# A change to a kernel

A Trainium2 kernel in raw Bass. Each change is traced through the code before it is run; then its result is given, and at the end why.

## The inputs

From the reference program:

~~~python
D_MODEL = 1024
BATCH = 1
SEQ = 256
DEPTH = 2
DEC_BATCH = 8
DEC_SEQ = 16
PAST_LEN = 256
CHUNK = 64
N_HEADS = 16
HEAD_DIM = D_MODEL // N_HEADS
D_FF = 2816
CONV_K = 31
N_A = DEPTH // 2
N_B = DEPTH - N_A
N_SUB = 3
ALPHA = float((2 * DEPTH) ** 0.25)
BETA = float((8 * DEPTH) ** -0.25)
Q_BLOCK = 128
LN_EPS = 1e-5
kernel_name = 'yoco_conformer_fox_stream_step'
_drawn_inputs = setup_inputs
def setup_inputs(seed: int = 0) -> dict:
    key = jax.random.key(seed)
    ks = jax.random.split(key, 40)
    n = lambda i, shape, s: jax.random.normal(ks[i], shape, jnp.float32) * s
    D = D_MODEL
    return {
        'x_prompt': n(0, (BATCH, SEQ, D), 1.0),
        'x_sample': n(1, (DEC_BATCH, DEC_SEQ, D), 1.0),
        'cache_conv': n(2, (N_A, DEC_BATCH, CONV_K - 1, D), 0.5),
        'cache_k': n(3, (DEC_BATCH, PAST_LEN, N_HEADS, HEAD_DIM), 1.0),
        'cache_v': n(4, (DEC_BATCH, PAST_LEN, N_HEADS, HEAD_DIM), BETA),
        'cache_logf': jax.nn.log_sigmoid(3.0 + n(5, (DEC_BATCH, PAST_LEN, N_HEADS), 1.0)),
        'c_prompt': n(6, (BATCH, D), 1.0),
        'c_sample': n(7, (DEC_BATCH, D), 1.0),
        'w_ada': n(8, (DEPTH, D, N_SUB * 3 * D), 0.1 * D ** -0.5),
        'b_ada': n(9, (DEPTH, N_SUB * 3 * D), 0.01),
        'ln_g': 1.0 + n(10, (DEPTH, N_SUB, D), 0.01),
        'ln_b': n(11, (DEPTH, N_SUB, D), 0.01),
        'ffn_w_gate': n(12, (DEPTH, 2, D, D_FF), D ** -0.5),
        'ffn_w_up': n(13, (DEPTH, 2, D, D_FF), D ** -0.5),
        'ffn_w_down': n(14, (DEPTH, 2, D_FF, D), BETA * D_FF ** -0.5),
        'pw1_w': n(15, (N_A, D, 2 * D), D ** -0.5),
        'pw1_b': n(16, (N_A, 2 * D), 0.01),
        'dw_w': n(17, (N_A, CONV_K, D), CONV_K ** -0.5),
        'dw_b': n(18, (N_A, D), 0.01),
        'conv_ln_g': 1.0 + n(19, (N_A, D), 0.01),
        'conv_ln_b': n(20, (N_A, D), 0.01),
        'pw2_w': n(21, (N_A, D, D), BETA * D ** -0.5),
        'pw2_b': n(22, (N_A, D), 0.01),
        'w_ada_kv': n(23, (D, 2 * D), 0.1 * D ** -0.5),
        'b_ada_kv': n(24, (2 * D,), 0.01),
        'w_k': n(25, (D, D), D ** -0.5),
        'w_v': n(26, (D, D), BETA * D ** -0.5),
        'w_f': n(27, (D, N_HEADS), D ** -0.5),
        'b_f': jnp.linspace(1.0, 6.0, N_HEADS, dtype=jnp.float32) + n(28, (N_HEADS,), 0.01),
        'w_q': n(29, (N_B, D, D), D ** -0.5),
        'w_o': n(30, (N_B, D, D), BETA * D ** -0.5),
    }
def setup_inputs(seed=0):
    import zlib
    import numpy as np
    out = dict(_drawn_inputs(seed))
    spreads = {}
    factors = {'cache_logf': 8.0,
     'b_ada': 3.721,
     'pw1_b': 5.351,
     'dw_b': 8.0,
     'conv_ln_g': 8.0,
     'conv_ln_b': 8.0,
     'pw2_b': 7.823,
     'b_ada_kv': 3.964}
    for name, (base, spread) in spreads.items():
        noise = np.random.default_rng([zlib.crc32(name.encode()), seed]).standard_normal(out[name].shape)
        drawn = base * np.exp(spread * noise) if base else spread * noise
        out[name] = __import__('jax').numpy.asarray(drawn.astype(out[name].dtype))
    for name, factor in factors.items():
        out[name] = (out[name] * factor).astype(out[name].dtype)
    return out
~~~

## The kernel

This version passes the check below. Parts that the changes do not touch are left out, as marked.

~~~python
from contextlib import ExitStack
import numpy as np
import concourse.bass as bass
from concourse import mybir
F32 = mybir.dt.float32
F32R = mybir.dt.float32r
ALU = mybir.AluOpType
ACT = mybir.ActivationFunctionType
AX = mybir.AxisListType
P = 128
D = 1024
KT = D // P
SEQ = 256
DB, DS = 8, 16
T = SEQ + DB * DS
FF = 2816
FT = FF // P
PAST = 256
H, HD = 16, 64
# ... lines 20 to 22 left out
UROW = HIST + SEQ + DB * (HIST + DS)
UW = UROW + 2
UR = UROW - 2
NG = 1 + DB
# ... lines 27 to 29 left out
RING = 4
DOWN_K = ((0, 8), (8, 7), (15, 7))
FFN_UNITS = 2 * FT + 3 * KT
NK = PAST + DS
# ... lines 34 to 38 left out
U_K = U_FFN1 + FFN_UNITS
U_V = U_K + KT
U_FFN2 = U_V + KT
# ... lines 42 to 65 left out
C_ID, C_ONES, C_SEL9, C_SELH, C_MP, C_MS, C_ONE = 0, 128, 256, 265, 521, 649, 665
N_CONST = 793
def build_program(nc, W, ADA, par_d, con_d, x_d, c_d, conv_d, cw_d, kt_d, v_d, lf_d, wf_d,
                  y_o, kT_o, v_o, lf_o, conv_o, ncp_d, ncs_d):
    with ExitStack() as ctx:
        place = [(nc.sbuf_base + 31) // 32 * 32]
        def at(name, shape, offset, dt=F32):
            return nc.alloc_sbuf_tensor_at(name, shape, dt, offset=offset)
        def sb(name, shape, dt=F32):
            n = int(np.prod(shape[1:])) * 4
            o = place[0]
            place[0] += (n + 31) // 32 * 32
            return at(name, shape, o, dt)
        def sem(name):
            return ctx.enter_context(nc.semaphore(name))
        xa = sb("xa", [P, KT, T])
        z = sb("z", [P, KT, T])
        hH = sb("hH", [P, KT, T], F32R)
        hL = sb("hL", [P, KT, T], F32R)
        raw = sb("raw", [P, RING, UNIT])
        wH = sb("wH", [P, RING, UNIT], F32R)
        wL = sb("wL", [P, RING, UNIT], F32R)
        araw = sb("araw", [P, 2, 4, 256])
        hid = place[0]
        hidH = sb("hidH", [P, FT, T], F32R)
        hidL = sb("hidL", [P, FT, T], F32R)
        BLK = KT * T * 4
        land = at("land", [P, FIRST_CHUNKS, 2, 4, 256], hid)
        h32 = at("h32", [P, KT, T], hid + 3 * BLK)
        uF = at("uF", [P, KT, UW], hid)
        taps4 = at("taps4", [P, 2, QUADS, P], hid + 4 * KT * UW)
        conv_in = at("conv_in", [P, KT, DB, HIST], hid + 4 * BLK)
        u4 = at("u4", [P, 2, 4, UW], hid + 3 * BLK)
        conv_st = at("conv_st", [P, KT, HIST * NG], hid + 3 * BLK + 32 * UW)
        assert 4 * KT * UW + 8 * QUADS * P <= 3 * BLK
        assert 3 * BLK + 32 * UW + 4 * KT * HIST * NG <= 2 * FT * T * 4
        kvH = at("kvH", [P, KT, T], hid, F32R)
        kvL = at("kvL", [P, KT, T], hid + BLK, F32R)
        kv32 = at("kv32", [P, KT, T], hid + 2 * BLK)
        kF = at("kF", [P, KT, T], hid + 3 * BLK)
        vS = at("vS", [P, 3, D], hid + 4 * BLK)
# ... lines 107 to 112 stand in the diff
        lf_e = at("lf_e", [H, T], hL_off + 8 * T)
        lf_g = at("lf_g", [H, T], hL_off + 12 * T)
        lf_n = at("lf_n", [H, T], hL_off + 16 * T)
        q32 = at("q32", [P, KT, T], hid)
        o = hid + BLK
        qP = at("qP", [P, 2, 2, SEQ], o)
        VP = at("VP", [P, 2, 2, P], o + 4096)
        KP = at("KP", [P, 2, SEQ], o + 6144)
        knS = at("knS", [P, 2, KT, DS], o + 8192)
        Kn = at("Kn", [P, KT, DB * DS], o + 12288)
        KTb = at("KTb", [P, 2, KT, PAST], o + 16384)
        Vb = at("Vb", [P, 2, 2, D], o + 32768)
        o += 49152
        prS = at("prS", [P, 4, 512], hH_off)
        PT = at("PT", [P, 2, 512], hH_off + 8192)
# ... lines 128 to 134 stand in the diff
        wf = sb("wf", [P, KT, H])
        Am = sb("Am", [P, 2, KT, NG])
        Bm = sb("Bm", [P, 2, KT, NG])
        Gm = sb("Gm", [P, 2, KT, NG])
        gA = sb("gA", [P, 7 * KT])
        bA = sb("bA", [P, 7 * KT])
        sg = sb("sg", [P, 2, T])
        tmp = sb("tmp", [P, 2, T])
        epS = sb("epS", [P, 2, DB * DS])
        zs = sb("zs", [P, T])
        rstd = sb("rstd", [P, T])
        mS = sb("mS", [P, T])
        msq = sb("msq", [P, T])
        cS = sb("cS", [P, T])
# ... lines 149 to 163 stand in the diff
        MEAN, VAR, ADB = bank[6], bank[4], bank[7]
        def pcol(name, c=0, n=1):
            a = PAR[name][0]
            return par[:, bass.ds(a + c, n)]
        par_in, wf_in, con_in, x_in, c_in, convc_in, lf_in, conv_out = (sem(n) for n in (
            "par_in", "wf_in", "con_in", "x_in", "c_in", "convc_in", "lf_in", "conv_out"))
        land_in = [sem(f"land_in{i}") for i in range(FIRST_CHUNKS)]
        w_in = [sem(f"w_in{i}") for i in range(RING)]
        w_hi = sem("w_hi")
        w_lo = sem("w_lo")
        w_used = sem("w_used")
        a_in = [sem(f"a_in{i}") for i in range(2)]
        a_mm, a_ev, a_tr, a_mod = (sem(n) for n in ("a_mm", "a_ev", "a_tr", "a_mod"))
        cact_ok, init_dve, init_pool = sem("cact_ok"), sem("init_dve"), sem("init_pool")
        z_ready = sem("z_ready")
        c_mm, cs_done, xc_done, xcp_done, y0_done = (sem(n) for n in (
            "c_mm", "cs_done", "xc_done", "xcp_done", "y0_done"))
        sq_done, sqs_done, ys_done, mean_ok, var_ok, msq_done = (sem(n) for n in (
            "sq_done", "sqs_done", "ys_done", "mean_ok", "var_ok", "msq_done"))
        ms_done, sd_done = sem("ms_done"), sem("sd_done")
        vr_done, rs_done, zc_done, zn_done = (sem(n) for n in (
            "vr_done", "rs_done", "zc_done", "zn_done"))
        ab0_done, ab_done, hp_done, hs1_done, hs_done, hh_done, hl_done, xa_done = (sem(n) for n in (
            "ab0_done", "ab_done", "hp_done", "hs1_done", "hs_done", "hh_done", "hl_done", "xa_done"))
        sm_done = sem("sm_done")
        gm_done = sem("gm_done")
        ep1_done = sem("ep1_done")
        sg_done = [sem(f"sg_done{i}") for i in range(4)]
        prod = [sem(f"prod{i}") for i in range(4)]
        hidh = [sem(f"hidh{i}") for i in range(4)]
        hidl = [sem(f"hidl{i}") for i in range(4)]
        hist_ok, sig_done, u_done, cv_mm, convst_ok = (sem(n) for n in (
            "hist_ok", "sig_done", "u_done", "cv_mm", "convst_ok"))
        taps_in = [sem(f"taps_in{i}") for i in range(2)]
        u4_in = [sem(f"u4_in{i}") for i in range(2)]
# ... lines 199 to 204 stand in the diff
        kp_in, vp_in, sk_in, sv_in = ([sem(f"{n}{i}") for i in range(2)] for n in ("kp_in", "vp_in", "sk_in", "sv_in"))
        om_done, o_mm = sem("om_done"), sem("o_mm")
        s_mm, nm_done, p_done, ri_done, pn_done, t_mm, pt_done, pv_mm, o_done = (sem(n) for n in (
            "s_mm", "nm_done", "p_done", "ri_done", "pn_done", "t_mm", "pt_done", "pv_mm", "o_done"))
        y_done = sem("y_done")
        GATE_VEC = [V_L0 + 2, V_L0 + 5, V_L0 + 8, V_L1 + 2, V_L1 + 5, V_L1 + 8]
        MODS = [(-1, 0, V_L0, False), (0, 1, V_L0 + 3, False), (2, 2, V_L0 + 6, False),
                (3, 3, V_KV, True), (3, 3, V_L1, False), (4, 4, V_L1 + 3, False), (5, 5, V_L1 + 6, False)]
# ... lines 213 to 220 left out
        def streams(ap):
            return ap.rearrange("p k (b t) -> p k b t", b=DB)
# ... lines 223 to 230 left out
        def width(kind, j):
            return P * (1 + j % 2) if kind == "p" else NK
        def window(ap, q):
            return (ap[:, q:q + SEQ],
                    ap[:, HIST + SEQ:UROW].rearrange("p (b t) -> p b t", b=DB)[:, :, q:q + DS])
        def over_tokens(ap, k):
            return ap.unsqueeze(3).to_broadcast([P, k, DB, DS])
# ... lines 238 to 243 left out
        def _(sp):
# ... lines 245 to 248 left out
            def w_units(n, count, wait=True):
                for j in range(count):
                    w_unit(n + j, j % RING, wait)
# ... lines 252 to 255 left out
            def ffn(fi):
                u, (c, na, nd) = FFN_U[fi], FFN_ADA[fi]
                if fi not in (0, 2):
                    w_units(u, RING)
                with sp.Fori(0, na) as i:
                    ada_chunk(c + i)
                    w_units(u + RING + RING * i, RING)
                if na < 11:
                    with sp.Fori(na, 11) as i:
                        w_units(u + RING + RING * i, RING)
                if nd:
                    with sp.Fori(0, 2) as i:
                        for dd in range(4):
                            ada_chunk(c + na + 4 * i + dd)
                            for j in range(3):
                                w_unit(u + 48 + 12 * i + 3 * dd + j, (3 * dd + j) % RING)
                else:
                    with sp.Fori(0, 5) as i:
# ... lines 274 to 280 stand in the diff
                if p == 1:
                    sp.dma_start(z[:], x_d).then_inc(x_in, 16)
                    w_units(U_FFN0, RING, wait=False)
            ffn(0)
            sp.dma_start(wf[:], wf_d).then_inc(wf_in, 16)
            sp.wait_ge(mean_ok, 1)
            sp.dma_start(conv_in[:], conv_d).then_inc(convc_in, 16)
            def conv_tile(d):
# ... lines 289 to 296 left out
            for i in range(4):
                w_units(U_PW1 + RING + RING * i, RING)
                for d in (2 * i - 1, 2 * i):
                    if d >= 0:
                        conv_tile(d)
            w_units(U_PW2 + RING, RING)
            conv_tile(KT - 1)
            sp.wait_ge(convst_ok, 1)
# ... lines 305 to 316 stand in the diff
            sp.dma_start(v_o.rearrange("(t p) n -> p t n", p=P), vS[:]).then_inc(kv_out, 16)
# ... lines 318 to 336 stand in the diff
            def next_k(b, s):
                sp.wait_ge(s_mm, JP + 2 * b - 2)
                stream_k(b, s)
            def next_v(b, s):
                sp.wait_ge(pv_mm, JP + 2 * b - 2)
                stream_v(b, s)
            for s in range(2):
                prompt_k(s, s)
                prompt_v(s, s)
            sp.dma_start(Kn[:], kT_o[:, :, SEQ:T]).then_inc(kn_in, 16)
            w_units(U_O, RING)
# ... lines 348 to 370 left out
            w_units(U_O + RING, RING)
# ... lines 372 to 378 left out
        def _(pool):
            g = nc.gpsimd
            g.memset(qbd[:], 0.0).then_inc(init_pool, 1)
            def center(n, q):
# ... lines 383 to 385 left out
                if q == 0:
                    g.tensor_tensor(z[:, 0, :], z[:, 0, :], cS[:], ALU.subtract).then_inc(y0_done, 1)
                else:
                    ks = slice(2 * q, 2 * q + 2)
                    g.tensor_tensor(xa[:, ks, :], xa[:, ks, :], cS[:].unsqueeze(1).to_broadcast([P, 2, T]),
                                    ALU.subtract).then_inc(xcp_done, 1)
            def add_tile(n, k):
                pool.wait_ge(z_ready, 2 + KT * n + k + 1)
                if k == 2:
                    g.tensor_tensor(zs[:], z[:, 1, :], z[:, 2, :], ALU.add).then_inc(ys_done, 1)
                elif k > 2:
                    pool.wait_ge(ys_done, 5 * n + k - 2)
                    g.tensor_tensor(zs[:], zs[:], z[:, k, :], ALU.add).then_inc(ys_done, 1)
            def add_square(n, k):
                pool.wait_ge(sq_done, KT * n + k + 1)
                if k == 1:
                    g.tensor_tensor(sqs[:], sqb[:, 0], sqb[:, 1], ALU.add).then_inc(sqs_done, 1)
                else:
                    pool.wait_ge(sqs_done, 6 * n + k - 1)
                    g.tensor_tensor(sqs[:], sqs[:], sqb[:, k % 2], ALU.add).then_inc(sqs_done, 1)
# ... lines 406 to 411 left out
            def modulate(mi):
# ... lines 413 to 416 left out
                for k0, nk in PARTS:
# ... lines 418 to 425 left out
                    g.tensor_tensor(dd, streams(z[:, ks, SEQ:T]),
                                    over_tokens(Am[:, mi % 2, ks, 1:NG], nk), ALU.mult).then_inc(hs1_done, nk)
                    pool.wait_ge(hs1_done, KT * mi + k0 + nk)
                    g.tensor_tensor(dd, dd, over_tokens(Bm[:, mi % 2, ks, 1:NG], nk), ALU.add)\
# ... lines 430 to 442 left out
            for k in range(KT):
                op = g.tensor_copy(uF[:, k, HIST + SEQ:UROW].rearrange("p (b t) -> p b t", b=DB)[:, :, 0:HIST],
# ... lines 445 to 452 left out
            for k in range(KT):
                g.tensor_copy(conv_st[:, k, 0:HIST], uF[:, k, SEQ:SEQ + HIST])
                op = g.tensor_copy(conv_st[:, k, HIST:].rearrange("p (b t) -> p b t", b=DB),
                                   uF[:, k, HIST + SEQ:UROW].rearrange("p (b t) -> p b t", b=DB)[:, :, DS:DS + HIST])
# ... lines 457 to 459 left out
            residual(2)
            sums(3)
            modulate(3)
            pool.wait_ge(f_mm, 1)
            pool.wait_ge(hl_done, 8 * M_KV + 8)
            modulate(4)
            residual(3)
            sums(4)
# ... lines 468 to 478 stand in the diff
                    rows = slice(HD * hh, HD * hh + HD)
                    g.tensor_copy(qbd[rows, s, :, DS * hh:DS * hh + DS], q32[rows, :, bass.ds(SEQ + DS * b, DS)])\
                        .then_inc(qbd_done, 1)
                    pool.wait_ge(qbd_done, 3 * b + hh + 2)
            g.memset(qP[:], 0.0).then_inc(init_pool, 1)
            pool.wait_ge(init_pool, 2)
            for s in range(2):
                pool.wait_ge(q_done, s + 1)
                pair_q(s, s)
# ... lines 488 to 504 left out
        def _(act):
            a = nc.scalar
            def refill(n, slot, wait_used=True):
# ... lines 508 to 510 left out
                a.activation(wH[:, slot, :], raw[:, slot, :], ACT.Copy).then_inc(w_hi, 1)
            def landed(n, slot):
                return 4 * n - 4 * slot + 16
            def ada_evac(c, bank=ADB):
                act.wait_ge(a_mm, c + 1)
                a.activation(adaS[:], bank[:, 0:256], ACT.Copy).then_inc(a_ev, 1)
            def ada_mods(c, bank=ADB, place=None):
                act.wait_ge(a_tr, (c if place is None else place) + 1)
                for j in range(2):
                    op = a.activation(mods[:, 2 * c + j, :], bank[:, 256 + 16 * j:256 + 16 * j + NG], ACT.Identity,
                                      bias=pcol("b_ada", 2 * c + j))
                op.then_inc(a_mod, 1)
            def shift(n):
                act.wait_ge(c_mm, n + 1)
                a.activation(cS[:], MEAN[:, 0:T], ACT.Copy, scale=float(KT)).then_inc(cs_done, 1)
            def square(n, k):
# ... lines 527 to 532 left out
                a.activation(sqb[:, k % 2], z[:, k, :], ACT.Square).then_inc(sq_done, 1)
            def mean_square(n, following=None):
                act.wait_ge(mean_ok, n + 1)
                a.activation(mS[:], MEAN[:, 0:T], ACT.Copy).then_inc(ms_done, 1)
                act.wait_ge(ms_done, n + 1)
                a.activation(msq[:], mS[:], ACT.Square).then_inc(msq_done, 1)
                act.wait_ge(vr_done, n + 1)
                a.activation(rstd[:], rstd[:], ACT.Sqrt, bias=eps[:, 0:1]).then_inc(sd_done, 1)
                if following is not None:
                    a.preload_act_table(following)
            def split_h(m, mi, src, dst):
                if mi:
                    act.wait_ge(ab_done, mi)
                for k0, nk in PARTS:
# ... lines 547 to 561 left out
                    a.activation(dst[:, k0:k0 + nk, :], src[:, k0:k0 + nk, :], ACT.Copy).then_inc(hh_done, nk)
# ... lines 563 to 569 left out
            def ffn(fi):
                u, (c, na, nd) = FFN_U[fi], FFN_ADA[fi]
                def gate_up(i, with_ada, mods_of=None):
                    for j in range(2):
# ... lines 574 to 576 left out
                        a.activation(sg[:, j, :], bank[2 * j][:, 0:T], ACT.Silu).then_inc(sg_done[fi], 1)
# ... lines 578 to 580 left out
                        a.activation(hidH[:, f, :], tmp[:, j, :], ACT.Copy).then_inc(hidh[fi], 1)
# ... lines 582 to 604 left out
                            ada_mods(c + na + dd)
                        if j == 1 and dd > 1:
                            square(n_ln, dd - 1)
                    if dd == 0:
                        shift(n_ln)
                    elif dd == 1:
                        square(n_ln, 0)
                square(n_ln, KT - 1)
                mean_square(n_ln, (ACT.Sigmoid, None, None, None)[fi])
# ... lines 614 to 620 stand in the diff
            split_h(M_S1, 1, h32, hH)
            act.wait_ge(hl_done, 8 * M_S1 + 8)
            for d in range(KT):
                j, n = d % 2, U_PW1 + 2 * d
                if d == 3:
                    shift(1)
                act.wait_ge(w_used, n + 2)
                act.wait_ge(u_done, d + 1)
                a.activation(sg[:, j, :], bank[2 * j + 1][:, 0:T], ACT.Sigmoid,
# ... lines 630 to 649 left out
            for k0, nk in PARTS:
# ... lines 651 to 655 left out
                a.activation(hH[:, k0:k0 + nk, :], h32[:, k0:k0 + nk, :], ACT.Copy).then_inc(hh_done, nk)
# ... lines 657 to 669 left out
            ffn(1)
            split_h(M_KV, 3, kv32, kvH)
            act.wait_ge(lf_chain, 1)
            a.activation(lf_e[:], lf_e[:], ACT.Exp, scale=-1.0).then_inc(lfe_done, 1)
            act.wait_ge(lfe_done, 1)
            a.activation(lf_g[:], lf_e[:], ACT.Ln, bias=1.0).then_inc(lfg_done, 1)
            with act.Fori(0, 2) as i:
                for j in range(RING):
                    n = U_K + RING * i + j
# ... lines 679 to 685 stand in the diff
                    n = U_V + RING * half + j
                    refill(n + RING, j)
                for t in range(3):
                    a.activation(vS[:, t, half * 512:(half + 1) * 512], bank[3 * half + t][:, :], ACT.Copy)\
                        .then_inc(vs_done, 1)
            act.wait_ge(kv_out, 32)
            ffn(2)
            split_h(M_S4, 5, h32, hH)
            act.wait_ge(xa_done, 5 * KT)
            with act.Fori(0, 2) as i:
                for j in range(RING):
                    n = U_Q + RING * i + j
                    act.wait_ge(w_used, n + 1)
                    a.activation(q32[:, RING * i + j, :], bank[j][:, 0:T], ACT.Copy, scale=HD ** -0.5)\
                        .then_inc(q_done, 1)
                    refill(n + RING, j)
            def soft(kind, i, j):
# ... lines 703 to 708 left out
                for hh in range(parts):
                    op = a.activation(prS[:, slot, hh * w:hh * w + w], bank[slot][:, hh * w:hh * w + w], ACT.Exp,
                                      bias=nmx[:, slot, hh:hh + 1], accum_out=rsm[:, slot, hh:hh + 1])
                op.then_inc(p_done, 1)
            def evac_t(kind, i, j):
                J, w = job(kind, i, j), 2 * width("p", j) if kind == "p" else 3 * P
                act.wait_ge(t_mm, J + 1)
                a.activation(PT[:, j % 2, 0:w], bank[4 + j % 2][:, 0:w], ACT.Copy).then_inc(pt_done, 1)
# ... lines 717 to 747 left out
        def _(dve):
# ... lines 749 to 754 left out
            def refill(n, slot):
                dve.wait_ge(w_hi, n + 1)
                v.tensor_tensor(wL[:, slot, :], raw[:, slot, :], wH[:, slot, :].bitcast(F32), ALU.subtract)\
                    .then_inc(w_lo, 1)
            def center(n, k0, nk):
                dve.wait_ge(cs_done, n + 1)
                v.tensor_tensor(xa[:, k0:k0 + nk, :], xa[:, k0:k0 + nk, :],
                                cS[:].unsqueeze(1).to_broadcast([P, nk, T]), ALU.subtract).then_inc(xc_done, 1)
            def normalise(n, h=None):
                def mean_out(k0, nk):
                    ks = slice(k0, k0 + nk)
                    v.tensor_tensor(z[:, ks, :], z[:, ks, :],
                                    mS[:].unsqueeze(1).to_broadcast([P, nk, T]), ALU.subtract)\
                        .then_inc(zc_done, nk)
                def scaled(k0, nk):
                    ks = slice(k0, k0 + nk)
                    dve.wait_ge(zc_done, KT * n + k0 + nk)
                    v.tensor_tensor(z[:, ks, :], z[:, ks, :],
                                    rstd[:].unsqueeze(1).to_broadcast([P, nk, T]), ALU.mult).then_inc(zn_done, nk)
# ... lines 774 to 778 left out
                v.tensor_tensor(rstd[:], VAR[:, 0:T], msq[:], ALU.subtract).then_inc(vr_done, 1)
                mean_out(2, 2)
                dve.wait_ge(sd_done, n + 1)
                v.reciprocal(rstd[:], rstd[:]).then_inc(rs_done, 1)
# ... lines 783 to 799 left out
            def prepare_first(pair):
# ... lines 801 to 803 left out
                gg = pcol("ln_g", 2 * pair, 2).unsqueeze(2).to_broadcast([P, 2, NG])
                bb = pcol("ln_b", 2 * pair, 2).unsqueeze(2).to_broadcast([P, 2, NG])
# ... lines 806 to 808 left out
            def prepare(mi):
# ... lines 810 to 812 left out
                gg = pcol("ln_g", e * KT, KT).unsqueeze(2).to_broadcast([P, KT, NG])
                bb = pcol("ln_b", e * KT, KT).unsqueeze(2).to_broadcast([P, KT, NG])
# ... lines 815 to 822 left out
            def rest(m, src, hi, lo, k0, nk):
                ks = slice(k0, k0 + nk)
                dve.wait_ge(hh_done, KT * m + k0 + nk)
                v.tensor_tensor(lo[:, ks, :], src[:, ks, :], hi[:, ks, :].bitcast(F32), ALU.subtract)\
# ... lines 827 to 836 left out
            def add_residual(r, d, src, par2, bias=None):
# ... lines 838 to 842 left out
                if bias is None:
                    v.scalar_tensor_tensor(z[:, d, 0:SEQ], src[:, 0:SEQ], G[:, d, 0:1], xa[:, d, 0:SEQ],
                                           ALU.mult, ALU.add)
                    v.tensor_tensor(epS[:, par2].rearrange("p (b t) -> p b t", b=DB),
                                    src[:, SEQ:T].rearrange("p (b t) -> p b t", b=DB),
                                    G[:, d, 1:NG].unsqueeze(2).to_broadcast([P, DB, DS]), ALU.mult)\
                        .then_inc(ep1_done, 1)
                else:
                    v.tensor_scalar(z[:, d, 0:SEQ], src[:, 0:SEQ], bias, G[:, d, 0:1], ALU.add, ALU.mult)
                    v.scalar_tensor_tensor(epS[:, par2].rearrange("p (b t) -> p b t", b=DB),
                                           src[:, SEQ:T].rearrange("p (b t) -> p b t", b=DB), bias,
                                           G[:, d, 1:NG].unsqueeze(2).to_broadcast([P, DB, DS]),
# ... lines 855 to 859 left out
            def ffn(fi):
                u, (c, na, nd) = FFN_U[fi], FFN_ADA[fi]
                r, n_ln = FFN_SUB[fi], FFN_LN[fi]
                with dve.Fori(0, 11) as i:
                    for j in range(2):
# ... lines 865 to 867 left out
                        v.tensor_tensor(tmp[:, j, :], sg[:, j, :], bank[2 * j + 1][:, 0:T], ALU.mult)\
# ... lines 869 to 872 left out
                        v.tensor_tensor(hidL[:, f, :], tmp[:, j, :], hidH[:, f, :].bitcast(F32), ALU.subtract)\
# ... lines 874 to 915 left out
            def conv_out_tile(d):
# ... lines 917 to 921 left out
                else:
                    dve.wait_ge(cs_done, 2)
                    v.scalar_tensor_tensor(z[:, d, :], acc, b, cS[:], ALU.add, ALU.subtract).then_inc(z_ready, 1)
            for d in range(KT):
# ... lines 926 to 929 left out
                v.scalar_tensor_tensor(uP, A[:, 0:SEQ], pcol("pw1_b", d), sg[:, j, 0:SEQ], ALU.add, ALU.mult)
                v.scalar_tensor_tensor(uS, A[:, SEQ:T].rearrange("p (b t) -> p b t", b=DB),
                                       pcol("pw1_b", d), sg[:, j, SEQ:T].rearrange("p (b t) -> p b t", b=DB),
# ... lines 933 to 958 left out
            step(v.tensor_scalar(lf_l[:], bank[6][0:H, 0:T], par[0:H, PAR["b_f"][0]:PAR["b_f"][0] + 1], None,
# ... lines 960 to 963 left out
            step(v.tensor_tensor(lf_n[:], lf_m[:], lf_g[:], ALU.subtract))
            dve.wait_ge(lf_in, 16)
            step(v.tensor_copy(lfS[:, :, PAST:NK], lf_n[:, SEQ:T].rearrange("h (b t) -> h b t", b=DB)))
            one_row = pcol("ln_g", 0)[0:H, :]
            for b in range(DB):
                v.tensor_tensor_scan(lfS[:, b, :], one_row.to_broadcast([H, NK]), lfS[:, b, :], 0.0,
                                     ALU.mult, ALU.subtract).then_inc(ncum_done, 1)
            v.tensor_tensor_scan(lfP[:], one_row.to_broadcast([H, SEQ]), lf_n[:, 0:SEQ], 0.0,
                                 ALU.mult, ALU.subtract).then_inc(ncum_done, 1)
# ... lines 973 to 978 stand in the diff
            ffn(2)
            for n in range(U_Q + RING, U_O + RING):
                refill(n, n % RING)
            def row_max(kind, i, j):
                slot, w = j % 4, width(kind, j)
                dve.wait_ge(s_mm, job(kind, i, j) + 1)
                if kind == "p":
                    v.tensor_reduce(nmx[:, slot, :], bank[slot][:, 0:2 * w].rearrange("p (h w) -> p h w", h=2),
# ... lines 987 to 990 left out
            def norm(kind, i, j):
# ... lines 992 to 996 left out
                if kind == "p":
                    pr = prS[:, slot, 0:2 * w].rearrange("p (h w) -> p h w", h=2)
                    v.tensor_tensor(pr, pr, rin[:, slot, :].unsqueeze(2).to_broadcast([P, 2, w]), ALU.mult)\
# ... lines 1000 to 1009 left out
            def out_stream(i, j):
                dve.wait_ge(o_mm, 4 * i + j + 1)
                for hh in range(2):
                    rows = slice(HD * hh, HD * hh + HD)
                    src = bank[4 + (j + 1) % 2][rows, 384:512].rearrange("p (k c) -> p k c", k=4)
                    op = v.tensor_copy(z[rows, 4 * (j % 2):4 * (j % 2) + 4, bass.ds(SEQ + DS * (2 * i + j // 2), DS)],
                                       src[:, :, DS * hh:DS * hh + DS])
# ... lines 1017 to 1040 left out
        def _(pe):
            mm = nc.tensor.matmul
            def tile_w(ring, slot, k):
                return ring[:, slot, k * P:(k + 1) * P]
            def unit(n, slot, out, movH, movL, k0=0, nk=8, start=True, stop=True, ready=None):
                pe.wait_ge(w_lo, n + 1)
                for k in range(nk):
                    if ready is not None and k % 2 == 0:
                        pe.wait_ge(hl_done, KT * ready + k + 2)
                    for q, (w, m) in enumerate(((wH, movH), (wH, movL), (wL, movH))):
                        op = mm(out, tile_w(w, slot, k), m[:, k0 + k, :],
                                start=start and k == 0 and q == 0, stop=stop and k == nk - 1 and q == 2)
                op.then_inc(w_used, 1)
            def lead(n0, movH, movL, ready, before={}):
                def three(j, k):
                    for q, (w, m) in enumerate(((wH, movH), (wH, movL), (wL, movH))):
                        op = mm(bank[j][:, 0:T], tile_w(w, j, k), m[:, k, :],
# ... lines 1058 to 1074 left out
            def ada_mm(c, tile, waits, bank=ADB, read=None):
# ... lines 1076 to 1078 left out
                for half in range(2):
                    waits(half)
                    for j in range(4):
                        op = mm(bank[32 * j:32 * j + 32, 0:256], cact[:, 4 * half + j, :], tile[:, half, j, :],
                                start=half == 0, stop=half == 1)
                op.then_inc(a_mm, 1)
            def ada_tr(c, bank=ADB):
                pe.wait_ge(a_ev, c + 1)
                for j in range(2):
                    op = mm(bank[:, 256 + 16 * j:256 + 16 * j + NG], adaS[:, P * j:P * j + P],
                            con[:, C_SEL9:C_SEL9 + NG], start=True, stop=True)
# ... lines 1090 to 1095 left out
            def shift(n):
                pe.wait_ge(z_ready, 2 + KT * n + 1)
                mm(MEAN[:, 0:T], ones, z[:, 0, :], start=True, stop=True).then_inc(c_mm, 1)
            def stats(n):
                pe.wait_ge(ys_done, 5 * (n + 1))
                mm(MEAN[:, 0:T], ones, zs[:], start=True, stop=False)
                pe.wait_ge(sqs_done, 6 * (n + 1))
                mm(VAR[:, 0:T], ones, sqs[:], start=True, stop=False)
                pe.wait_ge(z_ready, 2 + KT * (n + 1))
                mm(MEAN[:, 0:T], ones, z[:, KT - 1, :], start=False, stop=True).then_inc(mean_ok, 1)
                pe.wait_ge(sq_done, KT * (n + 1))
                mm(VAR[:, 0:T], ones, sqb[:, 1], start=False, stop=True).then_inc(var_ok, 1)
            def ffn(fi):
# ... lines 1109 to 1131 left out
                for dd in range(KT):
                    pe.wait_ge(z_ready, KT * FFN_LN[fi] + dd + 1)
                    for j, (k0, nk) in enumerate(DOWN_K):
                        n = u + 2 * FT + 3 * dd + j
                        pe.wait_ge(hidl[fi], k0 + nk)
                        unit(n, (3 * dd + j) % RING, bank[4 + dd % 2][:, 0:T], hidH, hidL, k0, nk,
                             start=j == 0, stop=j == 2)
                        if nd and j == 0:
                            ada_mm(c + na + dd, araw, ring_waits(c + na + dd))
                        if nd and j == 1:
                            ada_tr(c + na + dd)
# ... lines 1143 to 1149 stand in the diff
                    c = FIRST[p]
                    ada_mm(p, land[:, c], lambda half, c=c: pe.wait_ge(land_in[c], 32), (ADB, MEAN)[p % 2], p - 1)
                    if p % 2:
                        ada_tr(p - 1, (ADB, MEAN)[(p - 1) % 2])
                ada_tr(p, (ADB, MEAN)[p % 2])
            def first_two_pairs():
                first_pair(0)
                first_pair(1)
            ffn(0)
            def taps(d):
# ... lines 1160 to 1163 left out
                for part in range(2):
                    for q in range(QUADS):
                        for g in range(4):
                            rows = slice(32 * g, 32 * g + 32)
                            src = window(u4[:, s, g], 4 * q)[part]
                            acc = out[rows, 0:SEQ] if part == 0 else \
                                out[rows, SEQ:T].rearrange("p (b t) -> p b t", b=DB)
                            op = mm(acc, taps4[:, s, q, rows], src, start=q == 0, stop=q == QUADS - 1)
# ... lines 1172 to 1201 left out
            for k in range(KT):
                if k % 2 == 0:
                    pe.wait_ge(hl_done, KT * M_KV + k + 2)
                op = mm(bank[6][0:H, 0:T], wf[:, k, :], kv32[:, k, :], start=k == 0, stop=k == KT - 1)
            op.then_inc(f_mm, 1)
            lead(U_K, kvH, kvL, M_KV)
            for j in range(RING):
                pe.wait_ge(kf_done, j + 1)
                unit(U_K + RING + j, j, bank[j][:, 0:T], kvH, kvL)
            for half in range(2):
                if half == 0:
                    pe.wait_ge(kf_done, KT)
                for j in range(RING):
                    n = U_V + RING * half + j
                    pe.wait_ge(w_lo, n + 1)
                    for t in range(3):
                        tok = slice(P * t, P * t + P)
                        for kk in range(2):
                            k = 2 * j + kk
                            for q, (h, w) in enumerate(((kvH, wH), (kvH, wL), (kvL, wH))):
                                op = mm(bank[3 * half + t][:, :], h[:, k, tok],
                                        w[:, j, 512 * kk:512 * kk + 512],
                                        start=k == 0 and q == 0, stop=k == KT - 1 and q == 2)
                    op.then_inc(w_used, 1)
            pe.wait_ge(vs_done, 4)
            ffn(2)
            lead(U_Q, hH, hL, M_S4)
            for j in range(RING):
# ... lines 1230 to 1235 stand in the diff
                if kind == "p":
# ... lines 1237 to 1247 stand in the diff
                    hf = j % 2
# ... lines 1249 to 1263 stand in the diff
                pe.wait_ge(pn_done, J + 1)
                if kind == "s" and (not isinstance(i, int) or J >= JP + 3):
                    pe.wait_ge(o_done, J - 2)
                w = 2 * width("p", j) if kind == "p" else NK
                for c0 in range(0, w, P):
                    n = min(P, w - c0)
                    op = nc.tensor.transpose(bank[4 + j % 2][0:n, c0:c0 + P], prS[:, j % 4, c0:c0 + n], ident)
                op.then_inc(t_mm, 1)
            def values(kind, i, j):
# ... lines 1273 to 1280 left out
                if kind == "p":
# ... lines 1282 to 1284 left out
                    for hh in range(2):
                        rows = slice(HD * hh, HD * hh + HD)
                        for t in range(1 + qt):
                            c0 = (hh * (1 + qt) + t) * P
                            op = mm(bank[6][rows, 0:P], VP[:, s, t, rows], PT[:, j % 2, c0:c0 + P],
                                    start=t == 0, stop=t == qt)
                else:
                    hf = j % 2
                    if hf == 0:
                        pe.wait_ge(sv_in[s], 32 * i + 32)
                    for t in range(3):
                        rr = P if t < 2 else DS
                        for kk in range(4):
                            pair = slice(P * (4 * hf + kk), P * (4 * hf + kk) + P)
                            V = Vb[:, s, t, pair] if t < 2 else Vn[:, s, pair]
                            c0 = t * P + 32 * kk
                            op = mm(bank[6][32 * kk:32 * kk + 32, 0:P], PT[0:rr, j % 2, c0:c0 + 32], V,
                                    start=t == 0, stop=t == 2)
                op.then_inc(pv_mm, 1)
            def turn(kind, i, j):
                pe.wait_ge(om_done, 4 * i + j + 1)
                nc.tensor.transpose(bank[4 + (j + 1) % 2][:, 384:512], om[:, j % 2, :], ident).then_inc(o_mm, 1)
# ... lines 1307 to 1335 left out
def _weight_stream(i):
# ... lines 1337 to 1351 left out
    square(U_K, i["w_k"])
    W[U_V:U_V + KT] = i["w_v"].reshape(4, 2, P, 2, 512).transpose(3, 0, 2, 1, 4).reshape(KT, P, UNIT)
# ... lines 1354 to 1364 left out
    return cw.reshape(KT, P, QUADS * P)
def _constants():
    con = np.zeros((P, N_CONST), np.float32)
    r = np.arange(P)
    con[:, C_ID:C_ID + P] = np.eye(P)
    con[:, C_ONES:C_ONES + P] = 1.0 / D
    for g in range(NG):
        con[32 * np.arange(4) + g, C_SEL9 + g] = 1.0
# ... lines 1373 to 1378 stand in the diff
def kernel(**inputs):
    import concourse.bacc as bacc
    from concourse.bass_utils import run_bass_kernel_spmd as run
    i = {k: np.asarray(v) for k, v in inputs.items()}
    par = np.zeros((P, N_PAR), np.float32)
    def put(name, a):
        a0, n = PAR[name]
        par[:, a0:a0 + n] = a
# ... lines 1387 to 1395 left out
    par[0:H, PAR["b_f"][0]] = i["b_f"]
    ada = np.concatenate([i["w_ada"][0], i["w_ada_kv"], i["w_ada"][1]], 1)
    ada = ada.reshape(2, 4, P, CHUNKS, 256).transpose(3, 0, 2, 1, 4).reshape(2 * CHUNKS, P, 4, 256)
    x = np.concatenate([i["x_prompt"].reshape(SEQ, D), i["x_sample"].reshape(DB * DS, D)], 0)
    c = np.zeros((32, D), np.float32)
    c[0:1], c[1:NG] = i["c_prompt"], i["c_sample"]
    def fm(a):
        return np.ascontiguousarray(a.reshape(-1, KT, P).transpose(2, 1, 0))
    arrays = {
        "W": _weight_stream(i), "ADA": np.ascontiguousarray(ada), "par_d": par, "con_d": _constants(),
        "x_d": fm(x), "c_d": fm(c),
        "conv_d": fm(i["cache_conv"][0].reshape(DB * HIST, D)).reshape(P, KT, DB, HIST),
        "cw_d": _tap_blocks(i["dw_w"][0]),
        "kt_d": np.ascontiguousarray(
            i["cache_k"].reshape(DB, PAST, KT, P).transpose(0, 3, 2, 1)),
        "v_d": i["cache_v"].reshape(DB, PAST, D),
        "lf_d": np.ascontiguousarray(i["cache_logf"].transpose(2, 0, 1)),
        "wf_d": np.ascontiguousarray(i["w_f"].reshape(KT, P, H).transpose(1, 0, 2)),
    }
    outs = {"y_o": (P, KT, T), "kT_o": (P, KT, T), "v_o": (T, D), "lf_o": (H, T), "conv_o": (P, KT, HIST * NG)}
# ... lines 1416 to 1423 stand in the diff
        return np.asarray(a).transpose(2, 1, 0).reshape(-1, D)
    y, k, v, lf, cv = rows(r["y_o"]), rows(r["kT_o"]), r["v_o"], r["lf_o"].T, rows(r["conv_o"])
    return (y[:SEQ].reshape(1, SEQ, D), y[SEQ:].reshape(DB, DS, D),
            cv[:HIST].reshape(1, 1, HIST, D),
            k[:SEQ].reshape(1, SEQ, H, HD), v[:SEQ].reshape(1, SEQ, H, HD), lf[:SEQ].reshape(1, SEQ, H),
            cv[HIST:].reshape(1, DB, HIST, D),
            k[SEQ:].reshape(DB, DS, H, HD), v[SEQ:].reshape(DB, DS, H, HD), lf[SEQ:].reshape(DB, DS, H))
~~~

## The check

Each version is built for the chip and then run in the instruction-level simulator with its race detector on. The run must end, and the outputs must be finite and agree with the reference within bounds. A version can fail by a data race, a semaphore race, a deadlock, NaN or inf, wrong values, a read of memory that it has not written, or a refusal by the build. The simulator fills memory that was never written with NaN and refuses most reads of bytes that still belong to an earlier tile.

## Change 1, to the kernel above

~~~diff
--- before.py
+++ after.py
@@ -107,6 +107,10 @@
         hH_off = hH.manual_sbuf_range[0]
         lfS = at("lfS", [H, DB, NK], hH_off)
         lfP = at("lfP", [H, SEQ], hH_off + DB * NK * 4)
+        lfSL = at("lfSL", [H, DB, NK], hH_off, F32R)
+        lfPL = at("lfPL", [H, SEQ], hH_off + DB * NK * 4, F32R)
+        lfSH = at("lfSH", [H, DB, NK], hid + 4 * BLK, F32R)
+        lfPH = at("lfPH", [H, SEQ], hid + 4 * BLK + DB * NK * 4, F32R)
         hL_off = hL.manual_sbuf_range[0]
         lf_l = at("lf_l", [H, T], hL_off)
         lf_m = at("lf_m", [H, T], hL_off + 4 * T)
@@ -128,7 +132,7 @@
         Vn = at("Vn", [DS, 2, D], hL_off)
         assert o <= hid + 2 * FT * T * 4
         par = sb("par", [P, N_PAR])
-        con = sb("con", [P, N_CONST])
+        con = sb("con", [P, C_SELH])
         mods = sb("mods", [P, KT * N_VEC, NG])
         craw = sb("craw", [P, KT, 32])
         cact = sb("cact", [P, KT, 32])
@@ -149,15 +153,20 @@
         sqb = sb("sqb", [P, 2, T])
         sqs = sb("sqs", [P, T])
         eps = sb("eps", [P, 1])
+        conR = sb("conR", [P, P + N_CONST - C_SELH], F32R)
         adaS = sb("adaS", [P, 256])
         qbd = sb("qbd", [P, 2, KT, 2 * DS])
         nmx = sb("nmx", [P, 4, 2])
         rsm = sb("rsm", [P, 4, 2])
         rin = sb("rin", [P, 4, 2])
-        ncS = at("ncS", [H, 2, NK], sg.manual_sbuf_range[0])
+        ncS = at("ncS", [2 * H, 2, NK], sg.manual_sbuf_range[0], F32R)
+        ncSr = at("ncSr", [2 * H, 2, NK], rstd.manual_sbuf_range[0])
+        ncPr = at("ncPr", [2, 2, 2, SEQ], rstd.manual_sbuf_range[0] + 8 * NK)
         om = at("om", [P, 2, P], tmp.manual_sbuf_range[0])
-        ncP = at("ncP", [1, 2, 2, SEQ], zs.manual_sbuf_range[0])
+        ncP = at("ncP", [2, 2, 2, SEQ], zs.manual_sbuf_range[0], F32R)
         assert place[0] <= nc.sbuf_usable_end, place[0] - nc.sbuf_usable_end
+        R_ONE, R_MP, R_MS = (P + c - C_SELH for c in (C_ONE, C_MP, C_MS))
+        conS = at("conS", [P, N_CONST - C_SELH], sqb.manual_sbuf_range[0])
         ident = con[:, C_ID:C_ID + P]
         ones = con[:, C_ONES:C_ONES + P]
         bank = [ctx.enter_context(nc.psum_tensor(f"bank{i}", [P, 512], F32)) for i in range(8)]
@@ -199,6 +208,8 @@
         silu_done = sem("silu_done")
         kf_done, vs_done, f_mm, lf_chain, lfe_done, lfg_done, ncum_done, lfo_done = (sem(n) for n in (
             "kf_done", "vs_done", "f_mm", "lf_chain", "lfe_done", "lfg_done", "ncum_done", "lfo_done"))
+        nch_done, ncl_done, conr_done, ncp_done, ncs_done = (sem(n) for n in (
+            "nch_done", "ncl_done", "conr_done", "ncp_done", "ncs_done"))
         kv_out, nc_out, fin_out = sem("kv_out"), sem("nc_out"), sem("fin_out")
         q_done, qp_done, qbd_done = sem("q_done"), sem("qp_done"), sem("qbd_done")
         kn_in = sem("kn_in")
@@ -274,7 +285,8 @@
                         w_units(u + 48 + RING * i, RING)
             sp.dma_start(craw[:], c_d).then_inc(c_in, 16)
             sp.dma_start(par[:], par_d).then_inc(par_in, 16)
-            sp.dma_start(con[:], con_d).then_inc(con_in, 16)
+            sp.dma_start(con[:], con_d[:, 0:C_SELH]).then_inc(con_in, 16)
+            sp.dma_start(conS[:], con_d[:, C_SELH:N_CONST]).then_inc(con_in, 16)
             for p, c in enumerate(FIRST):
                 for j in range(2):
                     sp.dma_start(land[:, c, j], ADA[2 * c + j]).then_inc(land_in[c], 16)
@@ -305,12 +317,15 @@
             sp.dma_start(conv_o, conv_st[:]).then_inc(conv_out, 16)
             ffn(1)
             sp.dma_start(lfS[:, :, 0:PAST], lf_d).then_inc(lf_in, 16)
-            w_units(U_K + RING, RING)
-            sp.wait_ge(ncum_done, NG)
-            sp.dma_start(ncs_d, lfS[:]).then_inc(nc_out, 16)
-            sp.dma_start(ncp_d, lfP[:]).then_inc(nc_out, 16)
+            w_units(U_K + RING, 2 * RING)
+            sp.wait_ge(nch_done, 2)
+            sp.dma_start(ncs_d[0], lfSH[:].bitcast(F32)).then_inc(nc_out, 16)
+            sp.dma_start(ncp_d[0], lfPH[:].bitcast(F32)).then_inc(nc_out, 16)
+            sp.wait_ge(ncl_done, 2)
+            sp.dma_start(ncs_d[1], lfSL[:].bitcast(F32)).then_inc(nc_out, 16)
+            sp.dma_start(ncp_d[1], lfPL[:].bitcast(F32)).then_inc(nc_out, 16)
             sp.dma_start(lf_o, lf_n[:]).then_inc(nc_out, 16)
-            w_units(U_V, 3 * RING)
+            w_units(U_V + RING, 2 * RING)
             sp.wait_ge(kf_done, KT)
             sp.dma_start(kT_o, kF[:]).then_inc(kv_out, 16)
             sp.wait_ge(vs_done, 6)
@@ -318,19 +333,19 @@
             ffn(2)
             w_units(U_Q + RING, RING)
             sp.wait_ge(kv_out, 32)
-            sp.wait_ge(nc_out, 48)
+            sp.wait_ge(nc_out, 80)
             sp.wait_ge(hl_done, 8 * M_S4 + 8)
             sp.wait_ge(xa_done, 5 * KT)
             def prompt_k(pr, s):
                 sp.dma_start(KP[:, s], kT_o[:, pr, 0:SEQ]).then_inc(kp_in[s], 16)
-                sp.dma_start(ncP[:, s], ncp_d[bass.ds(2 * pr, 2), :].rearrange("(a h) s -> a h s", a=1))\
+                sp.dma_start(ncPr[:, s], ncp_d[:, bass.ds(2 * pr, 2), :])\
                     .then_inc(kp_in[s], 16)
             def prompt_v(pr, s):
                 sp.dma_start(VP[:, s], v_o[0:SEQ, bass.ds(P * pr, P)].rearrange("(t p) n -> p t n", p=P))\
                     .then_inc(vp_in[s], 16)
             def stream_k(b, s):
                 sp.dma_start(KTb[:, s], kt_d[b]).then_inc(sk_in[s], 16)
-                sp.dma_start(ncS[:, s], ncs_d[:, b, :]).then_inc(sk_in[s], 16)
+                sp.dma_start(ncSr[:, s], ncs_d[:, :, b, :].rearrange("a h n -> (a h) n")).then_inc(sk_in[s], 16)
             def stream_v(b, s):
                 sp.dma_start(Vb[:, s], v_d[b].rearrange("(t p) n -> p t n", p=P)).then_inc(sv_in[s], 16)
                 sp.dma_start(Vn[:, s], v_o[bass.ds(SEQ + DS * b, DS), :]).then_inc(sv_in[s], 16)
@@ -468,11 +483,15 @@
             modulate(5)
             residual(4)
             def pair_q(pr, s):
+                pool.wait_ge(kp_in[s], 16 * pr - 16 * s + 32)
+                g.tensor_copy(ncP[:, s], ncPr[:, s]).then_inc(ncp_done, 1)
                 for hh in range(2):
                     rows = slice(HD * hh, HD * hh + HD)
                     g.tensor_copy(qP[rows, s, hh, :], q32[rows, pr, 0:SEQ]).then_inc(qp_done, 1)
                     pool.wait_ge(qp_done, 2 * pr + hh + 1)
             def block_q(b, s):
+                pool.wait_ge(sk_in[s], 16 * b - 16 * s + 32)
+                g.tensor_copy(ncS[:, s], ncSr[:, s]).then_inc(ncs_done, 1)
                 g.tensor_copy(knS[:, s], Kn[:, :, bass.ds(DS * b, DS)]).then_inc(qbd_done, 1)
                 pool.wait_ge(qbd_done, 3 * b + 1)
                 for hh in range(2):
@@ -614,7 +633,9 @@
             act.wait_ge(c_in, 16)
             a.activation(cact[:], craw[:], ACT.Silu).then_inc(cact_ok, 1)
             act.wait_ge(par_in, 16)
-            act.wait_ge(con_in, 16)
+            act.wait_ge(con_in, 32)
+            a.activation(conR[:, 0:P], ident, ACT.Copy)
+            a.activation(conR[:, P:P + N_CONST - C_SELH], conS[:], ACT.Copy).then_inc(conr_done, 1)
             first_mods(0)
             split_h(M_S0, 0, h32, hH)
             ffn(0)
@@ -679,7 +700,10 @@
                     act.wait_ge(w_used, n + 1)
                     a.activation(kF[:, RING * i + j, :], bank[j][:, 0:T], ACT.Copy).then_inc(kf_done, 1)
                     refill(n + RING, j)
-            act.wait_ge(nc_out, 48)
+            act.wait_ge(ncum_done, NG)
+            a.activation(lfSH[:], lfS[:], ACT.Copy).then_inc(nch_done, 1)
+            a.activation(lfPH[:], lfP[:], ACT.Copy).then_inc(nch_done, 1)
+            act.wait_ge(nc_out, 80)
             split_h(M_S3, 4, kv32, hH)
             for half in range(2):
                 for j in range(RING):
@@ -973,6 +997,9 @@
             modulate(4)
             for n in range(U_K + RING, U_V + RING):
                 refill(n, n % RING)
+            dve.wait_ge(nch_done, 2)
+            v.tensor_tensor(lfSL[:], lfS[:], lfSH[:].bitcast(F32), ALU.subtract).then_inc(ncl_done, 1)
+            v.tensor_tensor(lfPL[:], lfP[:], lfPH[:].bitcast(F32), ALU.subtract).then_inc(ncl_done, 1)
             rest_h(M_S3, kv32, hH, hL)
             for n in range(U_V + RING, U_FFN2 + RING):
                 refill(n, n % RING)
@@ -1143,7 +1170,7 @@
                         if j == 0 and dd == 1:
                             shift(FFN_LN[fi])
                 stats(FFN_LN[fi])
-            pe.wait_ge(con_in, 16)
+            pe.wait_ge(con_in, 32)
             pe.wait_ge(cact_ok, 1)
             def first_pair(pair):
                 for p in (2 * pair, 2 * pair + 1):
@@ -1230,6 +1257,7 @@
                 pe.wait_ge(q_done, j + 1)
                 unit(U_Q + RING + j, j, bank[j][:, 0:T], hH, hL)
             pe.wait_ge(q_done, KT)
+            pe.wait_ge(conr_done, 1)
             def scores(kind, i, j):
                 J, S, w = job(kind, i, j), bank[j % 4], width(kind, j)
                 s = j // 2
@@ -1237,11 +1265,13 @@
                     if j % 2 == 0:
                         pe.wait_ge(kp_in[s], 32 * i + 32)
                         pe.wait_ge(qp_done, 4 * i + 2 * s + 2)
-                    mm(S[:, 0:2 * w], con[0:1, C_ONE:C_ONE + P], ncP[0:1, s, :, 0:w], start=True, stop=False)
+                        pe.wait_ge(ncp_done, 2 * i + s + 1)
+                    mm(S[:, 0:2 * w], conR[0:2, R_ONE:R_ONE + P], ncP[:, s, :, 0:w], start=True, stop=False)
                     qt = j % 2
+                    mm(S[:, 0:2 * w].rearrange("p (h c) -> p h c", h=2)[:, :, w - P:w], conR[:, 0:P],
+                       conR[:, R_MP:R_MP + P].unsqueeze(1).to_broadcast([P, 2, P]), start=False, stop=False)
                     for hh in range(2):
                         c0 = hh * w
-                        mm(S[:, c0 + w - P:c0 + w], ident, con[:, C_MP:C_MP + P], start=False, stop=False)
                         op = mm(S[:, c0:c0 + w], qP[:, s, hh, P * qt:P * qt + P], KP[:, s, 0:w],
                                 start=False, stop=hh == 1)
                 else:
@@ -1249,15 +1279,16 @@
                     if hf == 0:
                         pe.wait_ge(sk_in[s], 32 * i + 32)
                         pe.wait_ge(qbd_done, 6 * i + 3 * s + 3)
-                    mm(S[:, 0:NK], con[0:H, C_SELH + P * hf:C_SELH + P * hf + P], ncS[:, s, :],
+                        pe.wait_ge(ncs_done, 2 * i + s + 1)
+                    mm(S[:, 0:NK], conR[0:2 * H, P + P * hf:2 * P + P * hf], ncS[:, s, :],
                        start=True, stop=False)
+                    mm(S[:, PAST:NK], conR[:, 0:P], conR[:, R_MS:R_MS + DS], start=False, stop=False)
                     for kk in range(4):
                         mm(S[32 * kk:32 * kk + 32, 0:PAST], qbd[:, s, 4 * hf + kk, :], KTb[:, s, 4 * hf + kk, :],
                            start=False, stop=False)
                     for kk in range(4):
-                        mm(S[32 * kk:32 * kk + 32, PAST:NK], qbd[:, s, 4 * hf + kk, :],
-                           knS[:, s, 4 * hf + kk, :], start=False, stop=False)
-                    op = mm(S[:, PAST:NK], ident, con[:, C_MS:C_MS + DS], start=False, stop=True)
+                        op = mm(S[32 * kk:32 * kk + 32, PAST:NK], qbd[:, s, 4 * hf + kk, :],
+                                knS[:, s, 4 * hf + kk, :], start=False, stop=kk == 3)
                 op.then_inc(s_mm, 1)
             def transposes(kind, i, j):
                 J = job(kind, i, j)
@@ -1373,6 +1404,7 @@
     con[:, C_ONE:C_ONE + P] = 1.0
     for hf in range(2):
         con[8 * hf + r // DS, C_SELH + P * hf + r] = 1.0
+        con[H + 8 * hf + r // DS, C_SELH + P * hf + r] = 1.0
     con[:, C_MP:C_MP + P] = np.where(r[None, :] <= r[:, None], 0.0, NEG)
     con[:, C_MS:C_MS + DS] = np.where(np.arange(DS)[None, :] <= (r % DS)[:, None], 0.0, NEG)
     return con
@@ -1416,8 +1448,8 @@
     nc = bacc.Bacc("TRN2", target_bir_lowering=False, num_devices=1)
     args = [nc.dram_tensor(n, a.shape, F32, kind="ExternalInput").ap() for n, a in arrays.items()]
     args += [nc.dram_tensor(n, s, F32, kind="ExternalOutput").ap() for n, s in outs.items()]
-    args.append(nc.dram_tensor("ncp_d", (H, SEQ), F32, kind="Internal").ap())
-    args.append(nc.dram_tensor("ncs_d", (H, DB, NK), F32, kind="Internal").ap())
+    args.append(nc.dram_tensor("ncp_d", (2, H, SEQ), F32, kind="Internal").ap())
+    args.append(nc.dram_tensor("ncs_d", (2, H, DB, NK), F32, kind="Internal").ap())
     build_program(nc, *args)
     r = run(nc, [arrays], core_ids=[0]).results[0]
     def rows(a):
~~~

### Trace

1. Hunks in order.
 - 107: lfSL/lfPL alias lfS/lfP (hH); lfSH/lfPH are placed at hid + 4*BLK.
 - 128: con shrinks from 793 to 265 columns.
 - 149: adds conR; ncS becomes F32R on 32 partitions; adds ncSr, ncPr and conS as aliases; ncP becomes 2 partitions, F32R.
 - 199: five semaphores.
 - 274: con arrives in two DMAs, the second into conS.
 - 305: SP unit order, four split stores, nc_out total.
 - 318: nc_out 80; prompt_k and stream_k land in ncPr and ncSr.
 - 468: Pool copies ncPr to ncP and ncSr to ncS.
 - 614: ACT fills conR.
 - 679: ACT makes the high parts.
 - 973: DVE makes the low parts.
 - 1143, 1230, 1237, 1249: PE waits and the new score matmuls.
 - 1373: selector rows 16 to 31.
 - 1416: DRAM shapes gain a leading 2.

2. Constants. con_in receives 16 + 16, and both ACT and PE wait for 32, the full total, so no partial count passes. conS holds 793 - 265 = 528 words, 2112 bytes, inside sqb (2*384*4 = 3072). Its reader is ACT's Copy before `first_mods(0)`; the later writer of sqb is ACT's own `square`, which comes after ACT has waited for `a_tr`, raised by PE behind ACT's later `a_ev`. R_ONE = 128 + 649 - 265... the constants give C_ONE = 665, so R_ONE = 528 and its end is 656, exact. R_MP = 384 and R_MS = 512, ending at 528. The selector starts at column 128, two blocks of 128, ending at 384. All agree. The first conR Copy has no increment, but the second, later in ACT's FIFO, carries conr_done. Space: con gives back 2112 bytes and conR takes 2624, a growth of 512; the total cannot be formed from the printed lines.

3. High and low parts. BLK = 8*384*4 = 12288. lfSH is 8*272*4 = 8704 bytes, lfPH 1024, total 9728, inside the vS range of 12288. vS is first written by ACT after `act.wait_ge(nc_out, 80)`. nc_out gets two high stores, two low stores and lf_o: 5*16 = 80. ACT waits ncum_done for NG = 9, which is 8 + 1 scans. DVE waits nch_done 2 before writing lfSL over lfS; each element is read and written at one address by one instruction, and ACT's reads are finished. The low stores wait for ncl_done 2. split_h into hH then waits for nc_out 80. This part closes.

4. Does the new SP order deadlock? ACT's K loop refills U_K + 4 through U_K + 11 before reaching nch_done. SP now loads exactly 2*RING = 8 units, U_K + 4 through U_K + 11, before `sp.wait_ge(nch_done, 2)`. DVE's refills up to U_V + 3 come before its nch wait, and they cover the same units. SP then loads U_V + 4 through U_V + 11, the old end. No cycle is visible.

5. Selectors and scores. Row H + 8*hf + r//16 is set to 1, so rows 0..15 pick the high part and 16..31 the low part. The `(a h) n` view of ncs_d gives the same 32 rows, with h = 16 merging evenly. ncP puts high on partition 0 and low on 1, summed by two rows of ones. The first matmul of each group covers S[:, 0:NK] or S[:, 0:2*w] with start=True, so later pieces accumulate on set bits. For the mask, the view `[:, :, w-P:w]` has shape 128 x 2 x 128, matching the broadcast operand. Operands of both F32R matmuls are F32R on both sides, written through F32R names by ACT or Pool.

6. Counts for the copies. pair_q(pr, s) with pr = 2i + s waits 16*pr - 16*s + 32 = 32i + 32: 32 for pairs 0 and 1, 64 for pair 2, 128 for pair 7. ncp_done for the same pair is 2i + s + 1, matching PE's wait. The block form gives the same numbers. Both DMAs of a slot share one semaphore, but the wait is the full 32.

7. Do the four attention aliases overlap? The printed allocations run zs, rstd, mS, msq, cS, sqb, the first five being 384*4 = 1536 bytes each. With zs as 0: rstd 1536, mS 3072, msq 4608, cS 6144, sqb 7680.
 - ncP is [2, 2, 2, 256]: 4096 bytes per partition, so 0..4096; slot 0 is 0..2048, slot 1 is 2048..4096.
 - ncSr is 2*272*4 = 2176 bytes: 1536..3712.
 - ncPr starts at 1536 + 8*272 = 3712 and takes 4096: slot 0 is 3712..5760, slot 1 is 5760..7808.
 The partitions are 0..1 in both ncP and ncPr, and 0..31 for ncSr. So ncPr slot 0 and ncP slot 1 share bytes 3712..4096, and ncSr lies wholly inside ncP's range on partitions 0 and 1. The last 128 bytes of ncPr also enter sqb.

8. First trips over the shared 384 bytes. SP loads pair 0 into ncPr slot 0 and pair 1 into slot 1. Pool copies pair 0, then pair 1: the latter writes ncP slot 1 up to 4096, over already consumed ncPr slot 0 bytes. So far no loss. The shared bytes now hold head 1 of pair 1, offset 640..1024 of its 1024 bytes, tokens 160..255. Jobs 2 and 3 (s = 1) read slot 1; job 3, with w = 256, reads those tokens.

9. Next load: prompt_k(2, 0) writes ncPr slot 0 again. Its wait is in lines 348 to 370, left out. The printed form for streams is `sp.wait_ge(s_mm, JP + 2 * b - 2)`, which releases a slot once the block two back has been scored. With two slots, the prompt analogue would be 2 for pair 2: jobs 0 and 1 finished. That orders KP and old ncP slot 0, but not job 3's read of ncP slot 1, nor Pool's pair 1 copy into it. The DMA would then write 3712..4096 while these are pending. No printed semaphore in the hunks adds an order there; the only SP changes in this part are the destinations.

10. Streams. ncSr slot 0 is 1536..2624 and slot 1 2624..3712. stream_k formerly wrote ncS in sg, away from ncP, so it needed no order against prompt scoring. Now its DMA, and any early prefetch for blocks 0 and 1, writes ncP slots 0 and 1 on partitions 0 and 1. The place of the first stream_k is left out, but a prefetch during the last pairs would collide with jobs 12 to 15. The overlap on sqb closes: SP begins after hl_done and xa_done of the layer before, whose statistics have been read.

11. Weighing. Counts, shapes, constants and the hi/lo chain hold. A fault is the placement in step 7, and it turns into an unordered DMA write against PE's read and Pool's write of ncP, met first at pair 2. Wrong values could follow, but the race is met first. The residual doubt is the unseen prompt wait; it would have to be one slot stricter than double buffering needs. The forecast is a data race.

Verdict before the run: it fails with a data race (chance of passing: 10 in 100).

### Result

The version failed with a data race.

~~~text
RaceCondition: Single-core race (core 0)
WRITE(ncSr_122) without proper synchronization with prior op WRITE(ncP_125) which is Pool instruction #202, but this WRITE is only synchronized with Pool instructions through #200. The current op is SDMA packets on HWDGE queue of SP (qSPDynamicHW) engines 0,1,2,3,4,5,6,7,8,9,10,11,12,13,14,15 (#484 on engine 0).
Prior Instruction I-1857 :  PL TensorCopy wait:S[kp_in0]>=32 out=[dt.float32r@ncP_125_set:[[1024, 2], [1, 512]]] in=[dt.float32@ncPr_123_set:[[1024, 2], [1, 512]]]  update:S[ncp_done]++1
Current Instruction I-1104 :  SP DMACopy out=[dt.float32@ncSr_122_set:[[544, 32], [1, 272]]] in=[dt.float32@ncs_d_set:[[2176, 32], [1, 272]]] queue=qSPDynamicHW mode=Copy oob_is_err=True cce_op=AluOpType.bypass single_packet=False ant_dge_precooked=True  update:S[sk_in0]+=16
~~~

## Why change 1 failed

Another version passed the same check. Against the failing version:

~~~diff
--- before.py
+++ after.py
@@ -160,8 +160,8 @@
         rsm = sb("rsm", [P, 4, 2])
         rin = sb("rin", [P, 4, 2])
         ncS = at("ncS", [2 * H, 2, NK], sg.manual_sbuf_range[0], F32R)
-        ncSr = at("ncSr", [2 * H, 2, NK], rstd.manual_sbuf_range[0])
-        ncPr = at("ncPr", [2, 2, 2, SEQ], rstd.manual_sbuf_range[0] + 8 * NK)
+        ncSr = at("ncSr", [2 * H, 2, NK], msq.manual_sbuf_range[0])
+        ncPr = at("ncPr", [2, 2, 2, SEQ], msq.manual_sbuf_range[0] + 8 * NK)
         om = at("om", [P, 2, P], tmp.manual_sbuf_range[0])
         ncP = at("ncP", [2, 2, 2, SEQ], zs.manual_sbuf_range[0], F32R)
         assert place[0] <= nc.sbuf_usable_end, place[0] - nc.sbuf_usable_end
@@ -484,15 +484,16 @@
             residual(4)
             def pair_q(pr, s):
                 pool.wait_ge(kp_in[s], 16 * pr - 16 * s + 32)
-                g.tensor_copy(ncP[:, s], ncPr[:, s]).then_inc(ncp_done, 1)
                 for hh in range(2):
                     rows = slice(HD * hh, HD * hh + HD)
                     g.tensor_copy(qP[rows, s, hh, :], q32[rows, pr, 0:SEQ]).then_inc(qp_done, 1)
+                    if hh == 0:
+                        g.tensor_copy(ncP[:, s], ncPr[:, s]).then_inc(ncp_done, 1)
                     pool.wait_ge(qp_done, 2 * pr + hh + 1)
             def block_q(b, s):
                 pool.wait_ge(sk_in[s], 16 * b - 16 * s + 32)
+                g.tensor_copy(knS[:, s], Kn[:, :, bass.ds(DS * b, DS)]).then_inc(qbd_done, 1)
                 g.tensor_copy(ncS[:, s], ncSr[:, s]).then_inc(ncs_done, 1)
-                g.tensor_copy(knS[:, s], Kn[:, :, bass.ds(DS * b, DS)]).then_inc(qbd_done, 1)
                 pool.wait_ge(qbd_done, 3 * b + 1)
                 for hh in range(2):
                     rows = slice(HD * hh, HD * hh + HD)
@@ -1288,7 +1289,7 @@
                            start=False, stop=False)
                     for kk in range(4):
                         op = mm(S[32 * kk:32 * kk + 32, PAST:NK], qbd[:, s, 4 * hf + kk, :],
-                                knS[:, s, 4 * hf + kk, :], start=False, stop=kk == 3)
+                                knS[:, s, 4 * hf + kk, :], start=False, stop=True)
                 op.then_inc(s_mm, 1)
             def transposes(kind, i, j):
                 J = job(kind, i, j)
~~~

The message names two writes. The prior one is Pool's `g.tensor_copy(ncP[:, s], ncPr[:, s])`, waiting `kp_in0` >= 32: pair 0, slot 0. The current one is the SP DMA into `ncSr` that increments `sk_in0`, from `stream_k`. `ncP` starts at `zs` and `ncSr` at `rstd`, 1536 bytes later. Taking `zs` as 0, `ncP` slot 0 is 0..2048 and `ncSr` slot 0 is 1536..2624, so 512 bytes coincide on partitions 0 and 1.

The DMA is ordered only after Pool #200, and the copy is #202. It is likely a prefetch of block 0; its issue place is left out. The rule, two writes to the same bytes need an order, comes from the message. Before the change this DMA filled `ncS` in `sg`, apart from `ncP`.

The repair moves `ncSr` to `msq`, giving 4608..6784, and `ncPr` to 6784..10880, both beyond `ncP`'s end at 4096. That cures the overlap; it does not silence the check.

A chip could be harmed (not run). If the DMA lands after the copy, head 1 of pair 0 loses tokens 128..255 before job 1 reads them. If it lands first, the copy spoils two rows of block 0's high part. The DMA page says a completion semaphore is the ordering a kernel author has, and none links these two.

The trace in hindsight. The forecast was right. Step 7's byte ranges decided it, and step 10 named the reported buffers.

- Step 9 with step 11's "met first at pair 2": the reported clash is pair 0's copy against `ncSr`. Step 9 guessed the prompt wait from left-out lines.
- Step 9, "the only SP changes in this part are the destinations": the `ncp_d` and `ncs_d` source views changed too.
- Step 10, "during the last pairs" and "jobs 12 to 15": the DMA is synchronized only through Pool #200, before pair 0's copy #202.
- Step 2, "R_ONE = 128 + 649 - 265": the term is 665, giving the 528 it then uses.

The result settles that the stream load is early. The second overlap, `ncPr` with `ncP` slot 1, is gone in the passing version.

To carry over. When a change redirects DMA landings into aliased scratch, compute each alias's full byte range across all slots and its partitions. Compare it with every neighbour alive then, including buffers whose prefetch is issued before the earlier phase has finished.
